# A change to a kernel

A Trainium2 kernel in raw Bass. Each change is traced through the code before it is run; then its result is given, and at the end why.

## The inputs

From the reference program:

~~~python
D_MODEL = 1024
BATCH = 1
SEQ = 512
DEPTH = 2
CHUNK = 64
Q_BLOCK = 128
DSA_Q_BLOCK = 64
ROPE_THETA = 10000.0
HEAD_DIM = 64
LN_EPS = 1e-5
DIFF_HEADS = 4
DIFF_V_DIM = 2 * HEAD_DIM
DSA_HEADS = 8
IDX_HEADS = 4
DSA_TOPK_MAX = 256
IDX_W_SCALE = (IDX_HEADS * HEAD_DIM) ** -0.5
FOX_HEADS = 8
N_BRANCH = 3
BRANCH_WIDTH = 512
N_EXPERTS = 32
N_GROUPS = 4
EXPERTS_PER_GROUP = N_EXPERTS // N_GROUPS
TOP_K = 2
D_EXPERT = 512
MOE_BLOCK = 128
DEEPNORM_ALPHA = (2 * DEPTH) ** 0.25
DEEPNORM_BETA = (8 * DEPTH) ** -0.25
DIFF_QK_WIDTH = DIFF_HEADS * 2 * HEAD_DIM
DIFF_V_WIDTH = DIFF_HEADS * DIFF_V_DIM
DSA_WIDTH = DSA_HEADS * HEAD_DIM
IDX_Q_WIDTH = IDX_HEADS * HEAD_DIM
FOX_WIDTH = FOX_HEADS * HEAD_DIM
IN_SPLITS = (DIFF_QK_WIDTH, DIFF_QK_WIDTH, DIFF_V_WIDTH,
             DSA_WIDTH, DSA_WIDTH, DSA_WIDTH,
             IDX_Q_WIDTH, HEAD_DIM, IDX_HEADS,
             FOX_WIDTH, FOX_WIDTH, FOX_WIDTH, FOX_HEADS,
             N_BRANCH * D_MODEL)
def setup_inputs(seed: int = 0) -> dict:
    key = jax.random.key(seed)
    ks = jax.random.split(key, 20)
    def nrm(k, shape, scale):
        return jax.random.normal(k, shape, jnp.float32) * scale
    x = nrm(ks[0], (BATCH, SEQ, D_MODEL), 1.0)
    offset = jax.random.randint(ks[1], (BATCH, 1), 0, SEQ, dtype=jnp.int32)
    positions = offset + jnp.arange(SEQ, dtype=jnp.int32)[None, :]
    return {
        'x': x,
        'positions': positions,
        'ln_in_g': 1.0 + nrm(ks[2], (D_MODEL,), 0.02),
        'ln_in_b': nrm(ks[3], (D_MODEL,), 0.02),
        'w_in': nrm(ks[4], (DEPTH, D_MODEL, IN_WIDTH), D_MODEL ** -0.5),
        'b_forget': 3.0 + nrm(ks[5], (DEPTH, FOX_HEADS), 0.5),
        'diff_lam': nrm(ks[6], (DEPTH, 4, HEAD_DIM), 0.1),
        'diff_norm_g': 1.0 + nrm(ks[7], (DEPTH, DIFF_V_DIM), 0.02),
        'w_br': nrm(ks[8], (DEPTH, N_BRANCH, BRANCH_WIDTH, D_MODEL),
                    BRANCH_WIDTH ** -0.5 * DEEPNORM_BETA),
        'w_o': nrm(ks[9], (DEPTH, D_MODEL, D_MODEL), D_MODEL ** -0.5 * DEEPNORM_BETA),
        'ln1_g': 1.0 + nrm(ks[10], (DEPTH, D_MODEL), 0.02),
        'ln1_b': nrm(ks[11], (DEPTH, D_MODEL), 0.02),
        'w_router': nrm(ks[12], (D_MODEL, N_EXPERTS), D_MODEL ** -0.5),
        'b_router': nrm(ks[13], (N_EXPERTS,), 0.01),
        'w_gate': nrm(ks[14], (DEPTH, N_EXPERTS, D_MODEL, D_EXPERT), D_MODEL ** -0.5),
        'w_up': nrm(ks[15], (DEPTH, N_EXPERTS, D_MODEL, D_EXPERT), D_MODEL ** -0.5),
        'w_down': nrm(ks[16], (DEPTH, N_EXPERTS, D_EXPERT, D_MODEL),
                      D_EXPERT ** -0.5 * DEEPNORM_BETA),
        'ln2_g': 1.0 + nrm(ks[17], (DEPTH, D_MODEL), 0.02),
        'ln2_b': nrm(ks[18], (DEPTH, D_MODEL), 0.02),
    }
def setup_inputs(seed=0):
    import zlib
    import numpy as np
    out = dict(_drawn_inputs(seed))
    spreads = {}
    factors = {'diff_norm_g': 3.552}
    for name, (base, spread) in spreads.items():
        noise = np.random.default_rng([zlib.crc32(name.encode()), seed]).standard_normal(out[name].shape)
        drawn = base * np.exp(spread * noise) if base else spread * noise
        out[name] = __import__('jax').numpy.asarray(drawn.astype(out[name].dtype))
    for name, factor in factors.items():
        out[name] = (out[name] * factor).astype(out[name].dtype)
    return out
~~~

## The kernel

This version passes the check below. Parts that the changes do not touch are left out, as marked.

~~~python
import math
from contextlib import ExitStack
import numpy as np
import concourse.bass as bass
from concourse import mybir
ALU = mybir.AluOpType
ACT = mybir.ActivationFunctionType
AX = mybir.AxisListType
F32 = mybir.dt.float32
BF16 = mybir.dt.bfloat16
I32 = mybir.dt.int32
F32R = mybir.dt.float32r
U32 = mybir.dt.uint32
P = 128
T = 512
NT = T // P
D = 1024
KD = D // P
# ... lines 19 to 28 left out
NEXP = 32
# ... lines 30 to 33 left out
BW = 512
KB = BW // P
# ... lines 36 to 41 left out
PAIRS = 4
NSTEP = PAIRS * NT
Q_ORDER = (0, 3, 1, 2)
CAP = 64
NOV = (2 * T - 1) // CAP
OVQ = (T - 1) // CAP
NBLK = NEXP + NOV
EPT = NEXP
NTURN = NEXP // EPT
RING = 4
MRING = 3
XRING = RING + 7
PIECE = 4096
CROWS = 72
LN2_AFTER = 28
H_SLOT, H_LAST = 10, 87
assert H_LAST % XRING == 10 and H_LAST + XRING >= 3 * NEXP
UNIT = PIECE // 4
MAGIC = 12582912.0
PI_LO = 3.1415925
C1, C2 = 6.28125, 0.0019350051879882812
C3 = 2 * math.pi - C1 - C2
class Signal:
    def __init__(self, book, name, sem, turns=NTURN):
        self.book, self.sem, self.turns = book, sem, turns
# ... lines 67 to 70 left out
    def tick(self, key=None, by=1):
        s = self.book.scope
        self.n[s] += by
        if key is not None:
            self.marks[key] = (s, self.n[s])
        return by
# ... lines 77 to 90 left out
    def at(self, key, l=0, i=NTURN - 1):
        s, n = self.marks.get(key, ("pre", 0))
        return self.value(s, n, l, i)
# ... lines 94 to 104 left out
class Bank:
    def __init__(self, book, b, tensor, full, read):
        self.t = tensor
        self.full = Signal(book, f"bank{b}", full)
        self.read = read
def trunk(nc, book, ins, out):
# ... lines 111 to 114 left out
    h_rows = nc.dram_tensor("h_rows", [2 * T, D // 2], F32).ap()
    y_halves = nc.dram_tensor("y_halves", [2 * T * 2, D // 2], F32).ap()
    with ExitStack() as ctx:
        def sb(name, shape, dt=F32):
            return ctx.enter_context(nc.sbuf_tensor(name, shape, dt))
        def signal(name, turns=NTURN):
            return Signal(book, name, ctx.enter_context(nc.semaphore(name)), turns)
        ps = ctx.enter_context(nc.psum_tensor("ps", [P, 8, 512], F32))
        bank = [Bank(book, b, ps[:, b, :], ctx.enter_context(nc.semaphore(f"bank{b}_full")),
                     ctx.enter_context(nc.semaphore(f"bank{b}_read"))) for b in range(8)]
        h = sb("h", [P, NT, D])
        with nc.sbuf_tensor("xslot", [P, 2, PIECE], F32) as xslot:
            pass
        hT_hi, hT_lo = sb("hT_hi", [P, KD, T], F32R), sb("hT_lo", [P, KD, T], F32R)
        with nc.sbuf_tensor("wslot", [P, PIECE], F32) as wslot:
            pass
        w_hi, w_lo = sb("w_hi", [P, 2, UNIT], F32R), sb("w_lo", [P, 2, UNIT], F32R)
        with nc.sbuf_tensor("ring_r", [P, RING, PIECE], F32R) as ring_r:
            pass
        ring = sb("ring", [P, RING, PIECE])
        cf = sb("cf", [P, P + C + NEXP + 4 + 2 * NT])
        cb = sb("cb", [P, 5 * P + 8], BF16)
# ... lines 137 to 146 left out
        zeros = sb("zeros", [P, NEXP])
        wr = sb("wr", [P, KD * NEXP])
        hT_one = xslot[:, 0, :].rearrange("p (k t) -> p k t", t=T)
        br = sb("br", [P, NEXP])
        b_f = sb("b_f", [P, 1])
        lamw = sb("lamw", [P, 8])
        laminit = sb("laminit", [P, 2])
        norm_g = sb("norm_g", [P, P])
        iw = sb("iw", [P, NT, IDX_H])
        small = sb("small", [P, 36])
        stats = sb("stats", [P, NT, 2, 6])
        moments = sb("moments", [P, NT, 2])
        rstd = sb("rstd", [P, NT])
        with nc.sbuf_tensor("scr_r", [P, 18176], F32R) as scr_r:
            pass
        scr = sb("scr", [P, 18176])
        qT = scr[:, 0:2048].rearrange("p (b t) -> p b t", t=T)
        kT = scr[:, 2048:4096].rearrange("p (b t) -> p b t", t=T)
        v = scr[:, 4096:6144].rearrange("p (b t) -> p b t", t=T)
        yT = scr[:, 6144:10240].rearrange("p (b t) -> p b t", t=T)
        iqT = scr[:, 6144:7168].rearrange("p (b t) -> p b t", t=T)
        ikT = scr[:, 7168:7680]
        oT = scr[:, 10240:12288].rearrange("p (b t) -> p b t", t=T)
        pbuf = scr[:, 12288:14336].rearrange("p (n j k) -> p n j k", n=2, j=2)
        z = [scr[:, 12288:12800], scr[:, 12800:13312]]
        r1, r2 = scr[:, 13312:13824], scr[:, 13824:14336]
# ... lines 173 to 186 stand in the diff
        c_parts = scr[0:CROWS, 9728:9984].bitcast(BF16)
        keep = scr[:, 16384:17152].bitcast(BF16)
        cos, sin = scr[:, 17152:17664], scr[:, 17664:18176]
        onorm = [score3[:, 0:P], score3[:, P:2 * P]]
        ln_at = dict(ln0=4096, ln1=14336, ln2=4096)
        ln_params = {key: (scr[:, at:at + D], scr[:, at + D:at + 2 * D]) for key, at in ln_at.items()}
        xin = [scr[:, 12288:12800], scr[:, 12800:13312]]
        ysb = [scr[:, 15872:16384], scr[:, 16640:17152]]
        got = [[scr[:, 6144 + (2 * t + k) * 1024:6144 + (2 * t + k + 1) * 1024] for k in range(2)] for t in range(NT)]
        xT = [scr[:, 14336 + n * KD * C:14336 + (n + 1) * KD * C].rearrange("p (k c) -> p k c", c=C) for n in range(2)]
# ... lines 197 to 203 stand in the diff
        srt = scr[:, RT + 256:RT + 384].rearrange("p (g e) -> p g e", e=EPG)
        gsc = scr[:, RT + 384:RT + 416].rearrange("p (t g) -> p t g", g=8)
        gtop = scr[:, RT + 416:RT + 448].rearrange("p (t g) -> p t g", g=8)
# ... lines 207 to 232 left out
        wts_keep = sb("wts_keep", [P, 2, NT])
        sched = sb("sched", [1, 1 + NOV], I32)
# ... lines 235 to 250 left out
        ln_land = signal("ln_land")
        out_land = signal("out_land")
        land = [signal(f"land{s}", NTURN - 1) for s in range(XRING)]
# ... lines 254 to 276 left out
        rms_ready = signal("rms_ready")
        y_ready = signal("y_ready")
        gate_ready = signal("gate_ready")
        y_summed = signal("y_summed")
# ... lines 281 to 286 stand in the diff
        h_back = signal("h_back")
        first_ready = signal("first_ready")
        rows_written = signal("rows_written")
        xin_land = [signal(f"xin_land{n}") for n in range(2)]
# ... lines 291 to 310 left out
        pieces = ["idx"]
        for b in BRANCHES:
            pieces += [b + "q", b + "k", b + "v", b + "g0", b + "g1", b + "br"]
        pieces += ["wo0", "wo1"]
        in_slot = {name: n % MRING for n, name in enumerate(pieces)}
# ... lines 316 to 318 left out
        def cols(slot, k0=KD):
            return slots[slot].rearrange("p (k c) -> p k c", k=k0)
        IDX_W, IWT, FFT = 424, 32, 64
        idx_cols = ring[:, in_slot["idx"], 0:KD * IDX_W].rearrange("p (k c) -> p k c", c=IDX_W)
        units = [(name, q) for name in pieces if name[1:] != "br" and name[:2] != "wo" for q in range(4)]
        unit_no = {unit: n for n, unit in enumerate(units)}
        def raw_unit(name, q):
            w = cols(in_slot[name])
# ... lines 327 to 334 left out
        def wo_raw(k):
            return cols(in_slot["wo0" if k < KB else "wo1"], KB)[:, k % KB, :]
        def wo_lo(k):
            s = in_slot["wo0" if k < KB else "wo1"]
# ... lines 339 to 346 stand in the diff
            if name[1:] == "v" and q < 3:
                return None
            if name[1] == "g":
                return ("g", name[0], 4 * int(name[2]) + q)
# ... lines 351 to 357 left out
                eng.wait_ge(bank[b].full.sem, bank[b].full.at(key, l))
        last_reader = {"wo0": ("m", NT - 1, 1), "wo1": ("m", NT - 1, 1)}
        for b in BRANCHES:
            last_reader[b + "br"] = ("br", b, KD - 1)
# ... lines 362 to 368 stand in the diff
            return 4 if br == "d" else 4 + j
        def width(t):
            return (t + 1) * P
        def tile_of(n):
            return Q_ORDER[n % NT]
        def tok(t):
            return slice(t * P, (t + 1) * P)
        with nc.Block() as block:
            def over_load(sp, one, j, b):
                sp.wait_ge(over_y.sem, over_y.value("over", 0, 0, b))
# ... lines 379 to 383 left out
                sp.wait_ge(over_y.sem, over_y.value("over", 1, 0, b))
                alone(sp)
                sp.wait_ge(over_st.sem, over_st.value("over", 16, 0, b))
# ... lines 387 to 406 left out
            def _(sp):
                book.scope = "pre"
                def index_weights(one, key):
                    s = in_slot["idx"]
# ... lines 411 to 426 left out
                index_weights(slice(0, 1), "idx pre")
                count_blocks(sp)
                with sp.Fori(0, DEPTH) as l:
                    book.scope = "layer"
                    one = bass.ds(l, 1)
                    def multiplied(key, i=NTURN - 1):
                        b = book.where.get(key, 0)
                        sp.wait_ge(bank[b].full.sem, bank[b].full.at(key, l, i))
                        alone(sp)
                    def released(name):
                        if name in last_reader:
                            multiplied(last_reader[name])
                        else:
                            sp.wait_ge(lo_ready.sem, lo_ready.at((name, 3), l))
                            alone(sp)
                    for n, name in enumerate(pieces):
                        if name == "idx":
                            continue
                        s = in_slot[name]
                        if n == MRING:
# ... lines 447 to 455 left out
                        if n >= MRING:
                            released(pieces[n - MRING])
                        if name[1:] == "br":
                            parts = [(w_br[one, WBR[name[0]]].rearrange("o (k p) c -> p (o k) c", p=P), cols(s, KB))]
                        elif name[:2] == "wo":
                            r0 = int(name[2]) * BW
                            parts = [(w_o[one, r0:r0 + BW, :].rearrange("o (k p) c -> p (o k) c", p=P), cols(s, KB))]
                        else:
                            c = COL[name] if name in COL else COL["g"] + WBR[name[0]] * D + int(name[2]) * BW
# ... lines 465 to 467 left out
                    def expert_piece(n, key):
                        e, m = PIECES[n]
                        s, e = expert_slot(e, m), slice(e, e + 1)
                        src = (w_gate, w_up, w_down)[m][one, e].rearrange("o q p c -> p (o q c)")
                        sp.dma_start(slots[s], src).then_inc(land[s].sem, land[s].tick(key, 16))
                    def used(n, i=NTURN - 1):
# ... lines 474 to 483 stand in the diff
                            sp.wait_ge(rows_written.sem, rows_written.at("all", l))
                            alone(sp)
                        elif expert_slot(*PIECES[n]) == 4:
                            multiplied("router")
                        else:
                            multiplied(("m", NT - 1, 1))
                        expert_piece(n, ("first", n))
                    book.scope = "tail"
                    for n in range(3 * EPT - XRING):
                        used(n)
                        after = n + XRING
# ... lines 495 to 498 left out
                    multiplied(("y", EPT - 1))
# ... lines 500 to 510 left out
                    with sp.If(l < DEPTH - 1):
                        index_weights(slice(DEPTH - 1, DEPTH), "idx next")
# ... lines 513 to 515 left out
                for t in range(NT):
                    sp.wait_ge(h_ready.sem, h_ready.at(("ln2", t), DEPTH - 1))
                    alone(sp)
                    sp.dma_start(out[0, tok(t), :], h[:, t, :]).then_inc(out_land.sem, out_land.tick(by=16))
# ... lines 520 to 522 left out
            def _(pe):
                mm = nc.tensor.matmul
                turn = {"pj": 0}
                def free(b, l=0, i=0):
                    pe.wait_ge(bank[b].read, bank[b].full.now(l, i))
                def filled(ins, b, key):
                    book.where[key] = b
                    ins.then_inc(bank[b].full.sem, bank[b].full.tick(key))
                def in_sbuf(b, key, l=0, i=NTURN - 1):
                    pe.wait_ge(bank[b].read, bank[b].full.at(key, l, i))
                def transpose_tile(key, t, l=0):
                    pe.wait_ge(h_ready.sem, h_ready.at((key, t), l))
                    for half in range(2):
                        b = 2 * (t % 2) + half
                        free(b, l)
                        for k in range(4):
                            kd = 4 * half + k
                            ins = nc.tensor.transpose(bank[b].t[:, k * P:(k + 1) * P],
                                                      h[:, t, kd * P:(kd + 1) * P], ident)
                        filled(ins, b, (key, t, half))
# ... lines 543 to 545 left out
                def split_product(out, a, b, first, last):
                    mm(out, a[0], b[1], start=first, stop=False)
                    mm(out, a[1], b[0], start=False, stop=False)
                    return mm(out, a[0], b[0], start=False, stop=last)
# ... lines 550 to 618 left out
                def attention(br, l):
                    if br == "f":
                        pe.wait_ge(cum_ready.sem, cum_ready.at("cum", l))
                    else:
                        pe.wait_ge(roped.sem, roped.at((br + "k", KB - 1), l))
# ... lines 624 to 659 left out
                    def gate_half(n):
                        c, part = divmod(n, 2)
                        w = unit(br + "g" + str(c // 4), c % 4, l)
                        if part == 0:
                            free(6, l)
                        for k in range(part * KD // 2, (part + 1) * KD // 2):
                            ins = split_product(bank[6].t, w(k), hT(k), k == 0, k == KD - 1)
                        if part:
                            filled(ins, 6, ("g", br, c))
                    def values(n):
                        p, t = n // NT, tile_of(n)
                        b = o_bank(br, n)
                        free(b, l)
                        if br == "d":
                            in_sbuf(pt_bank(br, 0), ("pt", br, n, 0), l)
                            for k in range(t + 1):
                                ins = mm(bank[b].t[:, 0:P], ptb[:, n % 2, k * P:(k + 1) * P], v[:, k, tok(p)],
                                         start=(k == 0), stop=(k == t))
                        else:
                            for j in range(2):
                                in_sbuf(4 + j, ("pt", br, n, j), l)
# ... lines 681 to 687 left out
                    def turn_normed(n):
                        b = o_bank(br, n)
                        free(b, l)
                        filled(nc.tensor.transpose(bank[b].t[:, 0:P], onorm[n % 2], ident), b, ("on", n))
                    for n in range(NSTEP + 4):
                        if n < NSTEP:
                            scores(n)
                        if 2 <= n < NSTEP + 2:
                            turn_probs(n - 2)
                        if n < NSTEP:
                            gate_half(n)
                        if 3 <= n < NSTEP + 3:
# ... lines 700 to 702 left out
                def gated_output(br, l):
                    for n in ((NSTEP - 2, NSTEP - 1) if br == "d" else (NSTEP - 1,)):
                        b = o_bank(br, n)
                        in_sbuf(b, ("on", n) if br == "d" else ("o", br, n), l)
                    landed(br + "br", l)
                    wb = cols(in_slot[br + "br"], KB)
                    for c in range(KD):
                        free(c % 4, l)
                        for k in range(KB):
                            ins = mm(bank[c % 4].t, wb[:, k, c * P:(c + 1) * P], oT[:, k, :], start=(k == 0),
# ... lines 713 to 719 stand in the diff
                            for k in range(KD):
                                if t == 0 and half == 0:
                                    pe.wait_ge(wo_ready.sem, wo_ready.at(k, l))
# ... lines 723 to 734 stand in the diff
                    for k in range(KD):
                        ins = mm(bank[4].t[0:NEXP, before], wr[:, k * NEXP:(k + 1) * NEXP], hT_one[:, k, before],
                                 start=(k == 0), stop=(k == KD - 1))
                    filled(ins, 4, "router before")
                    in_sbuf(4, "router before", l)
                    alone(pe)
                    free(6, l)
                    alone(pe)
                    for t in range(NT - 1):
                        ins = nc.tensor.transpose(bank[6].t[:, t * NEXP:(t + 1) * NEXP], affT[:, tok(t)],
                                                  ident[0:NEXP, 0:NEXP])
                    filled(ins, 6, "aff")
                    transpose_tile("ln1", NT - 1, l)
                def turned(t, l):
                    for half in range(2):
                        in_sbuf(2 * (t % 2) + half, ("ln1", t, half), l)
                def route(l):
                    turned(NT - 1, l)
                    free(7, l)
                    for k in range(KD):
                        ins = mm(bank[7].t[:, 0:NEXP], hT_one[:, k, tok(NT - 1)], wr[:, k * NEXP:(k + 1) * NEXP],
                                 start=(k == 0), stop=(k == KD - 1))
                    filled(ins, 7, "router")
                    pe.wait_ge(hot_ready.sem, hot_ready.at("hot", l))
                    free(5, l)
# ... lines 760 to 765 left out
                    free(4, l)
                    for t in range(NT):
                        for half in range(2):
                            ins = mm(bank[4].t[half * C:(half + 1) * C, 0:1], first_hot[:, t * C:(t + 1) * C],
# ... lines 770 to 772 left out
                    free(5, l)
                    for k in range(2):
                        for t in range(NT):
                            for half in range(2):
                                ins = mm(bank[5].t[half * C:(half + 1) * C, 0:NBLK], row_hot[:, k, t, :],
# ... lines 778 to 780 left out
                def turn_rows(n, b):
                    for k in range(KD // 2):
                        ins = nc.tensor.transpose(bank[b].t[:, tok(k)], xin[n][:, tok(k)], ident)
                    return ins
                def gate_up(n, slots, b):
                    wg, wu = cols(slots[0]), cols(slots[1])
                    for k in range(KD):
                        rows = xT[n][:, 2 * (k % (KD // 2)) + k // (KD // 2), :]
                        mm(bank[b].t[0:C, :], rows, wg[:, k, :], start=(k == 0), stop=(k == KD - 1))
                        ins = mm(bank[b].t[C:2 * C, :], rows, wu[:, k, :], start=(k == 0),
                                 stop=(k == KD - 1))
# ... lines 792 to 810 left out
                def expert_turn(l, i):
                    def piece_landed(e, m):
                        s, n = expert_slot(e, m), piece_no[e, m]
                        pe.wait_ge(land[s].sem, land[s].at(("first", n % XRING), l) + i * land[s].total["pair"]
# ... lines 815 to 841 left out
                    pe.wait_ge(over_x.sem, over_x.value("over", 16, 0, b))
                    alone(pe)
                    turn_rows(0, 0).then_inc(over_t.sem, over_t.tick())
                    pe.wait_ge(over_w.sem, over_w.value("over", 48, 0, b))
                    pe.wait_ge(over_xT.sem, over_xT.value("over", 1, 0, b))
                    gate_up(0, (0, 1), 2).then_inc(over_gu.sem, over_gu.tick())
                    pe.wait_ge(over_h.sem, over_h.value("over", 1, 0, b))
                    alone(pe)
                    turn_hidden(0, 3).then_inc(over_ht.sem, over_ht.tick())
                    pe.wait_ge(over_hT.sem, over_hT.value("over", 1, 0, b))
                    down(0, 2, 6).then_inc(over_y.sem, over_y.tick())
                    pe.wait_ge(over_ye.sem, over_ye.value("over", 1, 0, b))
# ... lines 854 to 856 left out
                for b in range(4, 8):
                    pe.sem_inc(bank[b].full.sem, bank[b].full.tick())
                    pe.sem_inc(bank[b].read, 1)
                pe.sem_inc(over_y.sem, over_y.tick())
                count_blocks(pe)
                with pe.Fori(0, DEPTH) as l:
                    book.scope = "layer"
                    for b in range(4):
                        pe.wait_ge(bank[b].read, bank[b].full.now(l))
# ... lines 866 to 877 left out
                    for b in range(8):
                        pe.wait_ge(bank[b].read, bank[b].full.now(l))
# ... lines 880 to 883 left out
            def _(act):
                rope_n = [0]
                split = [0]
                def filled(b, key, l=0, i=NTURN - 1):
                    act.wait_ge(bank[b].full.sem, bank[b].full.at(key, l, i))
                def in_sbuf(b, key, l=0, i=NTURN - 1):
                    act.wait_ge(bank[b].read, bank[b].full.at(key, l, i))
                def copy(dst, b, src, scale=1.0):
                    nc.scalar.activation(dst, src, ACT.Copy, scale=scale).then_inc(bank[b].read, 1)
                def take_hT(key, l=0, tiles=range(NT)):
                    for t in tiles:
                        for half in range(2):
                            b = 2 * (t % 2) + half
                            filled(b, (key, t, half), l)
                            nc.scalar.activation(hT_hi[:, 4 * half:4 * half + 4, tok(t)], bank[b].t.rearrange(
                                "p (k c) -> p k c", c=P), ACT.Copy).then_inc(hT_hi_ready.sem,
                                                                            hT_hi_ready.tick((key, t, half)))
                def split_to(last, l):
                    while split[0] <= unit_no[last]:
# ... lines 903 to 907 left out
                        nc.scalar.activation(unit_part(w_hi, name, q), raw_unit(name, q), ACT.Copy).then_inc(
                            hi_ready.sem, hi_ready.tick((name, q)))
                        split[0] += 1
                def split_first(when, l=0):
                    s = in_slot["idx"]
                    for q in range(2):
                        act.wait_ge(land[s].sem, land[s].at("idx " + when, l))
                        nc.scalar.activation(unit_part(w_hi, "idx", q), raw_unit("idx", q), ACT.Copy).then_inc(
# ... lines 916 to 966 left out
                def attention(br, l):
                    first = unit_no[br + "g0", 0]
                    for n in range(NSTEP + 4):
                        if n < NSTEP:
# ... lines 971 to 975 left out
                            for j in range(2):
                                b = 2 * (n % 2) + j
                                nc.scalar.activation(pbuf[:, n % 2, j, 0:W], bank[b].t[:, 0:W], ACT.Exp,
                                                     bias=neg_max[n % 2][:, j:j + 1],
                                                     accum_out=psum_row[n % 2][:, j:j + 1]).then_inc(bank[b].read, 1)
                        if 2 <= n < NSTEP + 2:
# ... lines 982 to 987 left out
                        if n < NSTEP and n % 2:
                            filled(6, ("g", br, n // 2), l)
                            copy(gate[:, n // 2, :], 6, bank[6].t)
                        if 3 <= n < NSTEP + 3:
# ... lines 992 to 997 left out
                            else:
                                copy(oT[:, m // NT, tok(tile_of(m))], b, bank[b].t[:, 0:P])
                        if br == "d" and n >= 4:
# ... lines 1001 to 1003 left out
                            copy(oT[:, m // NT, tok(tile_of(m))], b, bank[b].t[:, 0:P])
                        if n < NSTEP and n % 2:
                            split_to(units[first + min(n // 2 + 2, KD - 1)], l)
                def gates(br, l):
                    first = unit_no[br + "g0", 0]
                    in_sbuf(6, ("g", br, KD - 1), l)
                    alone(act)
                    for c in range(KD):
                        nc.scalar.activation(gate[:, c, :], gate[:, c, :], ACT.Sigmoid).then_inc(
                            gate_ready.sem, gate_ready.tick((br, c)))
                        if c in (1, 3):
                            split_to(units[min(first + KD + c // 2, len(units) - 1)], l)
                def output_parts(l):
                    def round_weight(k):
                        name = "wo0" if k < KB else "wo1"
                        act.wait_ge(land[in_slot[name]].sem, land[in_slot[name]].at(name, l))
                        nc.scalar.activation(wo_hi(k), wo_raw(k), ACT.Copy).then_inc(
                            wo_rounded.sem, wo_rounded.tick(k))
# ... lines 1022 to 1028 stand in the diff
                book.scope = "pre"
                act.wait_ge(angle_ready.sem, angle_ready.at("angles"))
                nc.scalar.activation(sin, z[0], ACT.Sin).then_inc(act_seq.sem, act_seq.tick())
                nc.scalar.activation(cos, z[1], ACT.Sin).then_inc(act_seq.sem, act_seq.tick("trig"))
# ... lines 1033 to 1036 left out
                with act.Fori(0, DEPTH) as l:
# ... lines 1038 to 1048 left out
                    for t in range(1, NT):
                        for hd in range(IDX_H):
# ... lines 1051 to 1053 left out
                            nc.scalar.activation(relu[m % 2][:, 0:width(t)], bank[hd].t[:, 0:width(t)],
                                                 ACT.Relu).then_inc(bank[hd].read, 1)
# ... lines 1056 to 1061 left out
                    for t in range(NT):
                        for half in range(2):
                            b = 2 * (t % 2) + half
                            filled(b, ("ln1", t, half), l)
                            copy(hT_one[:, 4 * half:4 * half + 4, tok(t)], b,
                                 bank[b].t.rearrange("p (k c) -> p k c", c=P))
                        if t == NT - 2:
                            before = slice(0, (NT - 1) * P)
                            filled(4, "router before", l)
                            nc.scalar.activation(affT[:, before], bank[4].t[0:NEXP, before], ACT.Sigmoid).then_inc(
                                bank[4].read, 1)
                    filled(7, "router", l)
                    nc.scalar.activation(aff[:, NT - 1, :], bank[7].t[:, 0:NEXP], ACT.Sigmoid).then_inc(
                        bank[7].read, 1)
# ... lines 1076 to 1099 left out
                        act.wait_ge(over_gu.sem, over_gu.value("over", 1, 0, b))
# ... lines 1101 to 1104 left out
                    nc.scalar.activation(h[:, :, :], h[:, :, :], ACT.Copy, scale=ALPHA).then_inc(
# ... lines 1106 to 1111 left out
            def _(dve):
# ... lines 1113 to 1117 left out
                def filled(b, key, l=0, i=NTURN - 1):
                    dve.wait_ge(bank[b].full.sem, bank[b].full.at(key, l, i))
                def in_sbuf(b, key, l=0, i=NTURN - 1):
                    dve.wait_ge(bank[b].read, bank[b].full.at(key, l, i))
                def split_to(last, l):
                    while split[0] <= unit_no[last]:
                        name, q = units[split[0]]
                        dve.wait_ge(hi_ready.sem, hi_ready.at((name, q), l))
                        V.tensor_tensor(unit_part(w_lo, name, q), raw_unit(name, q),
                                        unit_part(w_hi, name, q).bitcast(F32), ALU.subtract).then_inc(
                            lo_ready.sem, lo_ready.tick((name, q)))
                        split[0] += 1
                def take_hT(key, t, l):
                    for half in range(2):
                        b = 2 * (t % 2) + half
                        dst = slice(4 * half, 4 * half + 4), tok(t)
                        dve.wait_ge(hT_hi_ready.sem, hT_hi_ready.at((key, t, half), l))
                        V.tensor_tensor(hT_lo[:, dst[0], dst[1]], bank[b].t.rearrange("p (k c) -> p k c", c=P),
                                        hT_hi[:, dst[0], dst[1]].bitcast(F32), ALU.subtract).then_inc(bank[b].read, 1)
                def split_first(when, l=0):
                    for q in range(2):
                        dve.wait_ge(hi_ready.sem, hi_ready.at((when, q), l))
                        V.tensor_tensor(unit_part(w_lo, "idx", q), raw_unit("idx", q),
                                        unit_part(w_hi, "idx", q).bitcast(F32), ALU.subtract).then_inc(
# ... lines 1142 to 1239 left out
                def attention(br, l):
# ... lines 1241 to 1248 left out
                    def normalise(n):
# ... lines 1250 to 1253 left out
                        in_sbuf(b, ("score", br, n, 0), l)
                        in_sbuf(b + 1, ("score", br, n, 1), l)
# ... lines 1256 to 1265 left out
                    def take_probs(n):
# ... lines 1267 to 1270 left out
                        V.tensor_copy(ptb[:, n % 2, 512:512 + W], bank[5].t[:, 0:W]).then_inc(bank[5].read, 1)
                    def head_norm(n):
# ... lines 1273 to 1275 left out
                        V.scalar_tensor_tensor(onorm[n % 2], bank[b].t[:, 0:P], rms[n % 2], norm_g[:, :], ALU.mult,
                                               ALU.mult).then_inc(bank[b].read, 1)
                    for n in range(NSTEP + 3):
                        if n < NSTEP:
                            row_max(n)
                        if 1 <= n < NSTEP + 1:
                            normalise(n - 1)
                        if br != "d" and 2 <= n < NSTEP + 2:
                            take_probs(n - 2)
                        if br == "d" and n >= 3:
                            head_norm(n - 3)
                        if 2 <= n < NSTEP and n % 2 == 0:
                            split_to(units[first + min(n // 2 + 1, KD - 1)], l)
# ... lines 1289 to 1295 stand in the diff
                        V.tensor_tensor(wo_lo(k), wo_raw(k), wo_hi(k).bitcast(F32), ALU.subtract).then_inc(
                            wo_ready.sem, wo_ready.tick(k))
                    for c in range(KD):
# ... lines 1299 to 1312 stand in the diff
                def gated_sum(br, l):
                    first = unit_no[br + "g0", 0]
                    for c in range(KD):
                        b = c % 4
# ... lines 1317 to 1320 left out
                        dst = yT[:, c, :] if br == BRANCHES[0] else prod
                        V.tensor_tensor(dst, gate[:, c, :], bank[b].t, ALU.mult).then_inc(bank[b].read, 1)
                        in_sbuf(b, ("br", br, c), l)
                        if br != BRANCHES[0]:
                            V.tensor_tensor(yT[:, c, :], yT[:, c, :], prod, ALU.add).then_inc(
                                y_ready.sem, y_ready.tick("y"))
                            dve.wait_ge(y_ready.sem, y_ready.now(l))
                        if c in (2, 4):
                            split_to(units[min(first + KD + c // 2 - 1, len(units) - 1)], l)
                def mixer_rows(l):
                    def source(t, half):
                        b = 4 + (2 * t + half) % 4
                        filled(b, ("m", t, half), l)
                        hh = h[:, t, half * 512:(half + 1) * 512]
                        V.scalar_tensor_tensor(hh, hh, ALPHA, bank[b].t, ALU.mult, ALU.add).then_inc(
                            bank[b].read, 1)
                        in_sbuf(b, ("m", t, half), l)
                    return source
                def route(l):
# ... lines 1340 to 1379 left out
                    V.tensor_copy(aff[:, 0:NT - 1], bank[6].t[:, 0:(NT - 1) * NEXP].rearrange(
                        "p (t e) -> p t e", e=NEXP)).then_inc(bank[6].read, 1)
# ... lines 1382 to 1447 left out
                def indices(l):
# ... lines 1449 to 1452 left out
                    V.scalar_tensor_tensor(y_at, at, half_less, empty, ALU.add, ALU.add).then_inc(bank[5].read, 1)
# ... lines 1454 to 1489 left out
                with dve.Fori(0, DEPTH) as l:
# ... lines 1491 to 1537 left out
                    def rows(e, i=0):
                        n = e % 2
                        filled(n, ("x", e), l, i)
                        V.tensor_copy(xT[n], bank[n].t.rearrange("p (k c) -> p k c", c=C)).then_inc(bank[n].read, 1)
# ... lines 1542 to 1544 left out
                    with dve.Fori(0, NTURN) as i:
                        book.scope = "pair"
                        def hidden(e):
# ... lines 1548 to 1550 left out
                            V.tensor_tensor(hid[n], act_g[n], bank[b].t[C:2 * C, :], ALU.mult).then_inc(bank[b].read, 1)
# ... lines 1552 to 1569 left out
                        dve.wait_ge(over_t.sem, over_t.value("over", 1, 0, b))
                        V.tensor_copy(xT[0], bank[0].t.rearrange("p (k c) -> p k c", c=C)).then_inc(
                            over_xT.sem, over_xT.tick())
                        dve.wait_ge(over_act.sem, over_act.value("over", 1, 0, b))
                        V.tensor_tensor(hid[0], act_g[0], bank[2].t[C:2 * C, :], ALU.mult).then_inc(
                            over_h.sem, over_h.tick())
                        dve.wait_ge(over_ht.sem, over_ht.value("over", 1, 0, b))
                        V.tensor_copy(hidT[0], bank[3].t[:, 0:FE * C].rearrange("p (k c) -> p k c", c=C)).then_inc(
                            over_hT.sem, over_hT.tick())
                        dve.wait_ge(over_y.sem, over_y.value("over", 1, 0, b))
# ... lines 1580 to 1583 left out
            def _(pool):
# ... lines 1585 to 1599 left out
                    pool.wait_ge(over_col.sem, over_col.value("over", 1 + step, 0, b))
                    alone(pool)
                def gather_rows(n, sig, key=None, idx=None):
                    pool.indirect_dma_start(
                        out=xin[n], out_offset=None, in_=h_rows,
                        in_offset=bass.IndirectOffsetOnAxis(ap=x_now[n] if idx is None else idx, axis=0),
                        bounds_check=2 * T - 1, oob_is_err=False).then_inc(sig.sem, sig.tick(key, 16))
                def scatter_rows(n, sig, key=None, idx=None):
                    pool.indirect_dma_start(
                        out=y_halves, out_offset=bass.IndirectOffsetOnAxis(ap=y_now[n] if idx is None else idx, axis=0),
                        in_=ysb[n], in_offset=None,
                        bounds_check=4 * T - 1, oob_is_err=False).then_inc(sig.sem, sig.tick(key, 16))
# ... lines 1612 to 1621 left out
                with pool.Fori(0, DEPTH) as l:
# ... lines 1623 to 1637 left out
                    for t in range(NT):
                        inverse_root("ln1", t, l)
                        pool.wait_ge(h_ready.sem, h_ready.at(("ln1", t), l))
                        alone(pool)
                        pool.dma_start(h_rows.rearrange("(t a) c -> t (a c)", a=2)[tok(t), :], h[:, t, :]).then_inc(
# ... lines 1643 to 1645 left out
                    pool.wait_ge(bank[4].read, bank[4].full.at("first", l))
# ... lines 1647 to 1651 left out
                    with pool.Fori(0, NTURN) as i:
# ... lines 1653 to 1658 left out
                        def store(e):
                            n = e % 2
                            pool.wait_ge(bank[6 + n].read, bank[6 + n].full.at(("y", e), l, i))
# ... lines 1662 to 1682 left out
                        pool.wait_ge(over_ye.sem, over_ye.value("over", 1, 0, b))
# ... lines 1684 to 1686 left out
                        pool.wait_ge(over_st.sem, over_st.value("over", 16, 0, b))
# ... lines 1688 to 1737 left out
~~~

## The check

Each version is built for the chip and then run in the instruction-level simulator with its race detector on. The run must end, and the outputs must be finite and agree with the reference within bounds. A version can fail by a data race, a semaphore race, a deadlock, NaN or inf, wrong values, a read of memory that it has not written, or a refusal by the build. The simulator fills memory that was never written with NaN and refuses most reads of bytes that still belong to an earlier tile.

## Change 1, to the kernel above

~~~diff
--- before.py
+++ after.py
@@ -173,14 +173,14 @@
         z_turned = [scr[:, 14336:14848], scr[:, 14848:15360]]
         gate = ring[:, MRING, :].rearrange("p (c t) -> p c t", t=T)
         prod = scr[:, 13312:13824]
-        y_sum = [scr[:, 12288:12800], scr[:, 12800:13312]]
+        score3 = sb("score3", [P, T])
+        last_prod, y_sum = score3[:, :], scr[:, 16384:16896]
         y_hi = scr_r[:, 6144:10240].rearrange("p (b t) -> p b t", t=T)
-        y_lo = scr_r[:, 0:4096].rearrange("p (b t) -> p b t", t=T)
+        y_lo = ring_r[:, MRING, :].rearrange("p (b t) -> p b t", t=T)
         ptb = scr[:, 14336:16384].rearrange("p (n w) -> p n w", n=2)
         relu = [scr[:, 14336:14848], scr[:, 14848:15360]]
         ffx, ffe = scr[0:8, 15360:15872], scr[0:8, 15872:16384]
         lamv = scr[:, 7680:7936].rearrange("p (a d) -> p a d", d=HD)
-        score3 = sb("score3", [P, T])
         score = {1: scr[:, 7936:8192], 2: scr[:, 9216:9600], 3: score3[:, :]}
         cT, c_rest = scr[0:8, 10240:10752], scr[0:8, 10752:11264]
         c_part = scr[0:8, 11264:11520].bitcast(BF16)
@@ -197,7 +197,7 @@
         act_g = hid = [scr[C:2 * C, 13312 + n * DE:13312 + (n + 1) * DE] for n in range(2)]
         hidT = [scr[:, 15360 + n * FE * C:15360 + (n + 1) * FE * C].rearrange("p (k c) -> p k c", c=C) for n in range(2)]
         RT = 14336
-        affT = scr[0:NEXP, 12288:12800]
+        affT = score3[0:NEXP, :]
         iwT = scr[0:IDX_H, 5120:5632]
         aff = scr[:, RT:RT + 128].rearrange("p (t e) -> p t e", e=NEXP)
         sel = scr[:, RT + 128:RT + 256].rearrange("p (t e) -> p t e", e=NEXP)
@@ -281,6 +281,7 @@
         y_rounded = signal("y_rounded")
         wo_rounded = signal("wo_rounded")
         wo_ready = signal("wo_ready")
+        low_used = signal("low_used")
         aff_ready = signal("aff_ready")
         hot_ready = signal("hot_ready")
         index_ready = signal("index_ready")
@@ -339,8 +340,9 @@
             return ring_r[:, s, (k % KB) * D:(k % KB + 1) * D]
         def wo_hi(k):
             if k < KB:
-                return hT_lo[:, 2 * k:2 * k + 2, :].rearrange("p k t -> p (k t)")
-            return (w_hi, w_lo)[(k - KB) // 2][:, k % 2, :]
+                at = (4096, 5120, 12288, 13312)[k]
+                return scr_r[:, at:at + D]
+            return hT_lo[:, 2 * (k - KB):2 * (k - KB) + 2, :].rearrange("p k t -> p (k t)")
         def unit_end(name, q):
             if name == "idx":
                 return ("iq0", "iq1", "ik", "iwff")[q]
@@ -362,7 +364,7 @@
         PIECES = [(0, 0), (0, 1)] + [p_ for e in range(1, EPT) for p_ in ((e, 0), (e, 1), (e - 1, 2))] + [(EPT - 1, 2)]
         piece_no = {p_: n for n, p_ in enumerate(PIECES)}
         def expert_slot(e, m):
-            return (0, MRING, 6, 7, 5, 1, 2, 9, 8, 4, H_SLOT)[piece_no[e, m] % XRING]
+            return (6, 7, 0, 1, 8, MRING, 5, 2, 9, 4, H_SLOT)[piece_no[e, m] % XRING]
         def o_bank(br, n):
             return (5, 7)[n % 2] if br == "d" else 7
         def pt_bank(br, j):
@@ -474,10 +476,14 @@
                         e, m = PIECES[n]
                         multiplied(("y" if m == 2 else "gu", e), i)
                     for n in range(XRING):
-                        if expert_slot(*PIECES[n]) < MRING:
-                            released([p_ for p_ in pieces if in_slot[p_] == expert_slot(*PIECES[n])][-1])
-                        elif expert_slot(*PIECES[n]) == MRING:
-                            sp.wait_ge(y_summed.sem, y_summed.at(KD - 1, l))
+                        if n == 0:
+                            multiplied(("o", "s", NSTEP - 1))
+                        elif n == 1:
+                            multiplied(("g", "s", KD - 1))
+                        elif expert_slot(*PIECES[n]) == 0:
+                            multiplied(("br", "s", KD - 1))
+                        elif expert_slot(*PIECES[n]) in (1, 8):
+                            sp.wait_ge(low_used.sem, low_used.at("m", l))
                             alone(sp)
                         elif expert_slot(*PIECES[n]) == H_SLOT:
                             multiplied("router")
@@ -713,7 +719,11 @@
                                      stop=(k == KB - 1))
                         filled(ins, c % 4, ("br", br, c))
                 def output(l):
-                    for t in range(NT):
+                    def product(t, half, k):
+                        at = slice(half * 512, (half + 1) * 512)
+                        return split_product(bank[4 + (2 * t + half) % 4].t, (y_hi[:, k, tok(t)], y_lo[:, k, tok(t)]),
+                                             (wo_hi(k)[:, at], wo_lo(k)[:, at]), k == 0, k == KD - 1)
+                    for t in range(NT - 1):
                         for half in range(2):
                             b = 4 + (2 * t + half) % 4
                             free(b, l)
@@ -723,12 +733,21 @@
                                     alone(pe)
                                     pe.wait_ge(y_ready.sem, y_ready.at(("y", k), l))
                                     alone(pe)
-                                at = slice(half * 512, (half + 1) * 512)
-                                ins = split_product(bank[b].t, (y_hi[:, k, tok(t)], y_lo[:, k, tok(t)]),
-                                                    (wo_hi(k)[:, at], wo_lo(k)[:, at]), k == 0, k == KD - 1)
+                                ins = product(t, half, k)
                             filled(ins, b, ("m", t, half))
                             if t and half == 0:
                                 transpose_tile("ln1", t - 1, l)
+                    t = NT - 1
+                    for half in range(2):
+                        free(4 + (2 * t + half) % 4, l)
+                    for k in range(KD):
+                        for half in range(2):
+                            ins = product(t, half, k)
+                            if k == KD - 1:
+                                filled(ins, 4 + (2 * t + half) % 4, ("m", t, half))
+                        if k == KB - 1:
+                            ins.then_inc(low_used.sem, low_used.tick("m"))
+                            transpose_tile("ln1", t - 1, l)
                     before = slice(0, (NT - 1) * P)
                     free(4, l)
                     turned(NT - 2, l)
@@ -1022,7 +1041,7 @@
                     round_weight(0)
                     for c in range(KD):
                         act.wait_ge(y_summed.sem, y_summed.at(c, l))
-                        nc.scalar.activation(y_hi[:, c, :], y_sum[c % 2], ACT.Copy).then_inc(
+                        nc.scalar.activation(y_hi[:, c, :], y_sum, ACT.Copy).then_inc(
                             y_rounded.sem, y_rounded.tick(c))
                         if c + 1 < KD:
                             round_weight(c + 1)
@@ -1289,7 +1308,7 @@
                 def last_sum(br, l):
                     def low(c):
                         dve.wait_ge(y_rounded.sem, y_rounded.at(c, l))
-                        V.tensor_tensor(y_lo[:, c, :], y_sum[c % 2], y_hi[:, c, :].bitcast(F32),
+                        V.tensor_tensor(y_lo[:, c, :], y_sum, y_hi[:, c, :].bitcast(F32),
                                         ALU.subtract).then_inc(y_ready.sem, y_ready.tick(("y", c)))
                     def low_weight(k):
                         dve.wait_ge(wo_rounded.sem, wo_rounded.at(k, l))
@@ -1299,14 +1318,13 @@
                         b = c % 4
                         dve.wait_ge(gate_ready.sem, gate_ready.at((br, c), l))
                         filled(b, ("br", br, c), l)
-                        V.tensor_tensor(prod, gate[:, c, :], bank[b].t, ALU.mult).then_inc(bank[b].read, 1)
-                        if c >= 2:
-                            dve.wait_ge(y_ready.sem, y_ready.at(("y", c - 2), l))
-                        in_sbuf(b, ("br", br, c), l)
-                        V.tensor_tensor(y_sum[c % 2], yT[:, c, :], prod, ALU.add).then_inc(
-                            y_summed.sem, y_summed.tick(c))
+                        V.tensor_tensor(last_prod, gate[:, c, :], bank[b].t, ALU.mult).then_inc(bank[b].read, 1)
                         if c:
                             low(c - 1)
+                            dve.wait_ge(y_ready.sem, y_ready.at(("y", c - 1), l))
+                        in_sbuf(b, ("br", br, c), l)
+                        V.tensor_tensor(y_sum, yT[:, c, :], last_prod, ALU.add).then_inc(
+                            y_summed.sem, y_summed.tick(c))
                         low_weight(c)
                         dve.wait_ge(y_summed.sem, y_summed.now(l))
                     low(KD - 1)
~~~

### Trace

1. The hunks in order.
 - Scratch: `score3` is declared earlier, `last_prod` is score3, and `y_sum` becomes one buffer at scr 16384:16896. `y_lo` moves from scr 0:4096 to ring slot 3, the bytes of `gate`.
 - `affT` moves from scr 12288 to score3.
 - A new signal `low_used`.
 - `wo_hi`: k 0..3 at scr 4096, 5120, 12288, 13312; k 4..7 in hT_lo.
 - `expert_slot`: tuple (0,3,6,7,5,1,2,9,8,4,10) becomes (6,7,0,1,8,3,5,2,9,4,10).
 - SP's release waits for the first 11 expert pieces.
 - PE `output`: the last tile runs k outer, half inner, on banks 6 and 7, with `transpose_tile("ln1", 2)` after k=3.
 - ACT and DVE use the single `y_sum`; `last_sum` is reordered.

2. `last_sum`, c=0: DVE writes last_prod, waits `in_sbuf`, writes y_sum, ticks y_summed(0). ACT copies it to y_hi[0] and ticks y_rounded(0). At c=1 DVE writes last_prod, runs `low(0)` (waits y_rounded(0), reads y_sum), then waits `y_ready.at(("y", 0))` before overwriting y_sum. Both readers of the single buffer are therefore finished. The last_prod reuse follows `y_summed.now`. c=7 is the same, and `low(7)` follows the loop.
 Can this cycle? y_rounded(0) needs only y_summed(0) and ACT's own order; `round_weight` waits only for weight landings. It closes.

3. Does y_lo over gate destroy a gate? `low(c-1)` writes the bytes of gate[c-1]. The multiply that read them was awaited by `in_sbuf(b, ("br", br, c-1))`, and ACT's sigmoid write by `gate_ready`. gate[c] is a different 512 columns. Ring slot 3 as an expert slot is piece 5 and falls to `multiplied(("m", NT - 1, 1))`, after PE's last y_lo read. It closes.

4. score3 holds onorm during branch d and affT later. ACT writes affT after consuming y_summed(7), which follows the last read of last_prod. It closes. y_sum overlaps `keep`, whose readers are left out. If PE reads it inside `scores`, `filled(b, ("br", br, 0))` covers it, since the Trainium skill states that matmuls complete in program order.

5. wo_hi 0 and 1 lie on v (4096:6144). ACT reaches `output_parts` after the oT copies of the s branch, whose matmuls end the v reads. wo_hi 2 and 3 lie on pbuf, whose transposes PE issued before those same values. wo_hi 4..7 lie on hT_lo, last read by ("g","s",7), whose copy ACT made. Later writers of 12288: the row gather follows `bank[4].read ... "first"`, issued by PE after every product. It closes.

6. PE's last tile. `free` covers banks 6 and 7, last used by t=1. Each bank has one start at k=0 and a stop at k=7, and the transposes go to banks 0 and 1, so no group's bits are cleared by another. `low_used` is attached to the matmul k=3, half=1, which carries no other increment. The new wait for h_ready ("ln1",2) now precedes both fills of tile 3; before, ("m",3,0) was filled first. DVE's norm loop is left out; the former order already required tile 2 to finish without ("m",3,1). A dependence on ("m",3,0) alone would deadlock, but no printed line shows one.

7. First loads. Slot definitions are left out; the allocations suggest 4 = hT_hi, 5 = hT_lo, 6 = scr 0:4096, 7 = w_hi/w_lo, 8 = scr 4096:8192, 9 = scr 8192:12288.
 - Piece 0 in slot 6 waits for ("o","s",15). scores(15) is issued at n=15 and values(15) at n=18, so qT and kT are free.
 - Piece 1 in slot 7 waits for ("g","s",7), the last gate product, so w_hi and w_lo are free.
 - Slot 0 holds sbr (piece 18, 18 % 3 = 0) and waits for its reader.
 - Slot 1 holds wo0 (19 % 3 = 1), slot 8 holds wo_hi 0 and 1 and y_hi 0..3 (6144:8192). Both are exactly the k<4 operands, so `low_used` is the right wait.
 - Slots 2, 5, 9 wait for ("m",3,1).
 The fit of slot 8 with `low_used` confirms it as 4096:8192. The beginning closes.

8. The end of the rotation. The tuple also decides which piece is last in a slot. PIECES gives (e,0) at 3e-1, (e,1) at 3e, (e-1,2) at 3e+1, up to 95.
 - Old slot 8 is position 8: pieces 8, 19, ..., 85. 85 = 3·28+1 is (27,2), finished with y of expert 27. The next would be 96, which does not exist.
 - New slot 8 is position 4: pieces 4, 15, ..., 81, 92. 92 = 3·31-1 is (31,0), the gate weights of expert 31.

9. Does anything else enter slot 8's bytes near the end? `ln_at` puts ln2 at 4096, so its parameters fill scr 4096:6144, the first half of slot 8. The constant `LN2_AFTER = 28` stands beside `H_SLOT, H_LAST`. Its use is in left-out lines, but its name and value fit a load issued after expert 28: in the old map slot 8 is dead after expert 27, so such a load is safe. The diff leaves the constant alone, and the assert checks only H_LAST.

10. Following that load in the new map: piece 92 is issued after `used(81)`. 81 = 3·27 is (27,1), so the wait is gu of expert 27. The ln2 load follows expert 28. Both write 4096:6144, and completion of expert 28 says nothing about piece 92 having landed. The Trainium skill (DMA page) states that nothing orders DMAs across the 16 engines, nor write completion on one; only the full semaphore does. PE then reads slot 8 for expert 31 while the ln2 load may write it. Only a wait past ("gu", 31) would order that, and a threshold of 28 is earlier.

11. Other ends: slot 6's last piece is now 88, slot 7's 89; position 10 stays with H_SLOT, so 87 still holds. The overflow path uses slots 0..2 after the SP's `multiplied(("y", EPT - 1))`. No other clash is visible.

12. Weighing: the mixer rearrangement closes throughout, apart from the unseen norm order in step 6. The moved tail of slot 8 collides with the ln2 parameters if `LN2_AFTER` means what its name says; that is two unordered writes and an unordered read of the same SBUF bytes, caught as a data race before the wrong values reach the check. The exact use of the constant is not printed, which leaves some chance of a pass. The forecast is a data race.

Verdict before the run: it fails with a data race (chance of passing: 23 in 100).

### Result

The version failed with a data race.

~~~text
RaceCondition: Single-core race (core 0)
WRITE(scr) without proper synchronization with prior op WRITE(scr) that updates land8 to 144, but this WRITE only waited on land8 >= 128. Both are SDMA packets (numbered per (queue, engine) ring, over the whole run, in the order their producers registered them): prior is packets on HWDGE queue of SP (qSPDynamicHW) engines 0,1,2,3,4,5,6,7,8,9,10,11,12,13,14,15 (#127 on engine 0); current is packets on SWDGE queue 0 (qPoolDynamic) engines 0,1,2,3,4,5,6,7,8,9,10,11,12,13,14,15 (#67 on engine 0): different DMA queues, and nothing but a waited semaphore orders packets across queues. Remedy: wait th [cut]
Prior Instruction I-805 :  SP DMACopy out=[dt.float32@scr_set+4096:[[18176, 128], [1, 4096]], R64[SP_bcreg0_lo:SP_bcreg0_hi]] in=[dt.float32@in_w_gate_set:R[SP_tmp_803][[4096, 128], [1, 4096]], R64[SP_bcreg0_lo:SP_bcreg0_hi]] queue=qSPDynamicHW mode=Copy oob_is_err=True cce_op=AluOpType.bypass single_packet=False ant_dge_precooked=True  update:S[land8]+=16
Current Instruction I-13408 :  PL DMACopy out=[dt.float32@scr_set+4096:[[18176, 128], [1, 1024]], R64[Pool_bcreg0_lo:Pool_bcreg0_hi]] in=[dt.float32@in_ln2_g_set:R[Pool_tmp_12924][[0, 128], [1, 1024]], R64[Pool_bcreg0_lo:Pool_bcreg0_hi]] queue=qPoolDynamic mode=Copy oob_is_err=True cce_op=AluOpType.bypass single_packet=False ant_dge_precooked=False  update:S[ln_land]+=16
~~~

## Trying a fix

Step 10 found it: the prior SP write of `w_gate` raises `land8` to 144, the ninth slot-8 piece, 92; the Pool `ln2_g` load at scr 4096 waited only for 128. Message cut at its remedy. Slot 8 needs an eight-piece position; exchanging it with slot 9 restores 85 as last.

~~~diff
--- before.py
+++ after.py
@@ -365,5 +365,5 @@
         piece_no = {p_: n for n, p_ in enumerate(PIECES)}
         def expert_slot(e, m):
-            return (6, 7, 0, 1, 8, MRING, 5, 2, 9, 4, H_SLOT)[piece_no[e, m] % XRING]
+            return (6, 7, 0, 1, 9, MRING, 5, 2, 8, 4, H_SLOT)[piece_no[e, m] % XRING]
         def o_bank(br, n):
             return (5, 7)[n % 2] if br == "d" else 7
~~~

Slot 8 again takes pieces 8 to 85, eight increments of 16, so the wait for `land8` at 128 covers its last landing. Slot 9 moves to position 4 and ends at piece 92; the original map already took it to 95. Its first load still waits for ("m", NT - 1, 1). Only one early load is given up. The remaining risk is a fault in left-out lines, perhaps across the layer boundary, that this race hid. Chance of passing: 84 in 100.

The patched version passed the check.

The pass confirms that slot 8 in an eight-piece position no longer races with the ln2 load; it was not run on a chip. The patch cures the fault and keeps `LN2_AFTER = 28`. It gives up the early load of slot 8: piece 4 now waits for ("m", NT - 1, 1), as does piece 8, whose own `low_used` wait adds nothing. "needs an eight-piece position" holds only while the ln2 load keeps its time.

## Why change 1 failed

The rule that decides the case: only a waited completion semaphore orders DMAs on different queues, as the message and the Trainium skill's DMA page both state. Before the change slot 8 ended at piece 85, (27, 2), so its last load had been consumed before the ln2 load.

On a chip either data could overwrite the other, and expert 31 still has to read those bytes, so wrong weights or wrong ln2 parameters are possible (not run).

The trace in hindsight. The forecast was right, and by the real cause. Steps 8 to 10 decided it, and they hold. Step 7's slot map was inferred from allocations; the message's `scr_set+4096` with 4096 columns confirms slot 8. Step 9 guessed the use of `LN2_AFTER` from its name; the message supports it, and the patched version passes with the constant unchanged once slot 8 again ends at piece 85. Step 6's doubt about the unseen norm order was not what stopped the run, which had already reached the ln2 load among the last experts; the patched version keeps that order and ends, which removes the doubt in the simulator.

To carry over. When a slot permutation of a rotating weight ring changes, recompute the last piece each slot receives and compare it with every constant, here `LN2_AFTER`, that times a reuse of that slot's bytes outside the ring's own loads. The reuse must wait for the last piece both to have landed and to have been read.
